# A change to a kernel

A Trainium2 kernel in raw Bass. Each change is traced through the code before it is run; then its result is given, and at the end why.

## The inputs

From the reference program:

~~~python
D_MODEL = 1024
BATCH = 1
SEQ = 512
DEPTH = 1
DEC_BATCH = 8
DEC_SEQ = 8
PAST_LEN = 256
PAGE_SIZE = 128
HEAD_DIM = 64
CONV_DIM = 512
CONV_WIDTH = 3
DIL_PAIRS = ((128, 1), (512, 4), (2048, 16))
DIL_GROUP_HEADS = 4
DIL_HEADS = DIL_GROUP_HEADS * len(DIL_PAIRS)
DIL_DIM = DIL_HEADS * HEAD_DIM
DIL_OUT_DIM = DIL_GROUP_HEADS * HEAD_DIM
DIL_BLOCK = 128
NSA_HEADS = 8
NSA_KV_HEADS = 2
NSA_GROUP = NSA_HEADS // NSA_KV_HEADS
NSA_Q_DIM = NSA_HEADS * HEAD_DIM
NSA_KV_DIM = NSA_KV_HEADS * HEAD_DIM
CMP_BLOCK = 32
CMP_STRIDE = 16
CMP_HIDDEN = 128
SEL_BLOCK = 64
SEL_TOPK = 16
SEL_FORCE = 1000.0
SEL_QCHUNK = 64
NSA_WINDOW = 512
WIN_BLOCK = 128
REL_BUCKETS = 32
REL_MAX_DIST = 2048
N_BIAS_HEADS = DIL_HEADS + NSA_HEADS
N_EXPERTS = 16
N_EXPERT_GROUPS = 4
EXPERTS_PER_GROUP = N_EXPERTS // N_EXPERT_GROUPS
TOP_K = 2
D_EXPERT = 512
MOE_BLOCK = 128
PLE_DIM = 256
DEEPNORM_ALPHA = (2 * DEPTH) ** 0.25
DEEPNORM_BETA = (8 * DEPTH) ** -0.25
LN_EPS = 1e-5
NEG = -1e30
~~~

The reference program's inputs, by name, type and shape:

~~~text
x_prompt: float32 [1, 512, 1024]
x_sample: float32 [8, 8, 1024]
state_conv: float32 [1, 8, 2, 512]
cache_dil_w128: float32 [1, 8, 128, 2, 4, 64]
cache_dil_w512: float32 [1, 8, 256, 2, 4, 64]
cache_dil_w2048: float32 [1, 8, 256, 2, 4, 64]
cache_nsa_win: float32 [1, 8, 256, 2, 2, 64]
cache_nsa_kv: float32 [1, 20, 128, 4, 2, 64]
page_table: int32 [8, 2]
p_prompt: float32 [1, 1, 512, 256]
p_sample: float32 [1, 8, 8, 256]
w_in: float32 [1, 1024, 8216]
conv_w: float32 [1, 3, 512]
cmp_pos: float32 [1, 2, 32, 64]
cmp_w1: float32 [1, 2, 2048, 128]
cmp_w2: float32 [1, 2, 128, 64]
w_branch_conv: float32 [1, 512, 1024]
w_branch_dil: float32 [1, 256, 1024]
w_branch_nsa: float32 [1, 512, 1024]
w_out: float32 [1, 1024, 1024]
ln1_g: float32 [1, 1024]
ln1_b: float32 [1, 1024]
ln2_g: float32 [1, 1024]
ln2_b: float32 [1, 1024]
router_w: float32 [1024, 16]
router_b: float32 [16]
expert_w_gate: float32 [1, 16, 1024, 512]
expert_w_up: float32 [1, 16, 1024, 512]
expert_w_down: float32 [1, 16, 512, 1024]
ple_w_gate: float32 [1, 1024, 1024]
ple_w_proj: float32 [1, 256, 1024]
rel_bias: float32 [32, 20]
~~~

## The kernel

This version passes the check below. Parts that the changes do not touch are left out, as marked.

~~~python
from contextlib import ExitStack
import numpy as np
import concourse.bass as bass
from concourse import mybir
F32 = mybir.dt.float32
I32 = mybir.dt.int32
U32 = mybir.dt.uint32
ALU = mybir.AluOpType
ACT = mybir.ActivationFunctionType
AX_X = mybir.AxisListType.X
P = 128
D = 1024
# ... lines 13 to 19 left out
QT = SEQ // P
# ... lines 21 to 30 left out
CLAMP = 1e29
# ... lines 32 to 54 left out
    for kind, (step, reach) in enumerate([(1, 511), (1, 128), (4, 512), (16, 2048)]):
# ... lines 56 to 114 left out
    if kind in ("dil_q", "nsa_q"):
        return a % 2 == 1
    return kind in ACT_EMPTIES
def owners(tasks, by_act):
    done, out = [0, 0], []
    for kind, a in tasks:
        act = by_act(kind, a)
        done[act] += 1
        out.append((act, done[act]))
    return out, done[1], done[0]
def prompt_pairs():
    return [("dil", c, qt) for c in range(2) for qt in range(QT)] + [("nsa", j, qt) for j in range(4) for qt in range(QT)]
# ... lines 127 to 131 left out
PAIRS_P = prompt_pairs()
N_PAIRS, N_DIL = len(PAIRS_P), QT * 2
UNITS = sample_units()
def segments(unit):
    kind, _, qt = unit
    if kind == "dil":
        return [P * min(2, qt + 1), P * (qt + 1), P * (qt + 1)]
    if kind == "nsa":
        return [PROMPT_CMP, P * (qt + 1), P * (qt + 1)]
    if kind == "sdil":
        return [136, 264, 264]
    return [SAMPLE_CMP, 264, 264]
def first_column(unit, s):
    if unit[0] in ("dil", "sdil"):
        return sum(segments(unit)[:s])
    return (0, 256, 768)[s] if unit[0] == "nsa" else (0, 16, 280)[s]
def key_tiles(unit):
    out = []
    for s, w in enumerate(segments(unit)):
        out += [(s, a, min(P, w - a)) for a in range(0, w, P)]
    return out
def pair_fills(v):
    tiles = key_tiles(PAIRS_P[v])
# ... lines 155 to 168 stand in the diff
            tiles = len(key_tiles(UNITS[u - 2]))
            fills += [("probs", u - 2, f) for f in range((tiles + 3) // 4)]
        if u and begins_half(u):
            fills += [("keys", 4 * UNITS[u][1] + n, f) for n in range(4) for f in range(4)]
        if u >= 4 and UNITS[u - 4][0] == "sdil":
            fills.append(("sums", u - 4, 0))
    return fills
FILLS = fill_plan()
RING = 4
PAIR_FILLS = [x for x in FILLS if x[0] == "pair"]
TILE_ORDER = [QT] + list(range(QT))
PLACE = {i: x for x, i in enumerate(TILE_ORDER)}
def later_tasks():
    t = []
    for c in range(KC):
        for b in range(3):
            t += [("gate", (c, b)), ("branch", (c, b))]
    for x, i in enumerate(TILE_ORDER):
# ... lines 187 to 198 left out
def later_by_act(kind, a):
    return kind in ("gate", "ple_gate", "router", "affinity", "p_T") or (kind == "x1_T" and a[1] == 1)
def emptied_before(owner, n):
    return owner[n]
def kernel_body(nc, A, C, O):
# ... lines 204 to 206 left out
    for n, t in enumerate(proj):
# ... lines 208 to 210 left out
    lat = {t: n for n, t in enumerate(later)}
    fill_at = {f: n for n, f in enumerate(FILLS)}
    f_owner, f_act, f_dve = owners([(k, (w, f)) for k, w, f in FILLS], lambda k, a: k in ("pair", "probs"))
    ring_at = {f: n for n, f in enumerate(PAIR_FILLS)}
# ... lines 215 to 220 left out
    for n, (kind, a) in enumerate(proj):
        if kind in FEATURE or kind == "rows":
            group_done[group_of(kind, a)[0]] = n + 1
    ctx = ExitStack()
    with ctx:
        arena = ctx.enter_context(nc.sbuf_tensor("arena", [P, 53200], F32))
        ps = ctx.enter_context(nc.psum_tensor("ps", [P, 8, 512], F32))
        def sem(name):
            return ctx.enter_context(nc.semaphore(name))
# ... lines 230 to 239 left out
        def dram(name, shape, dt=F32):
            return nc.dram_tensor(name, shape, dt, kind="Internal").ap()
# ... lines 242 to 272 left out
        ring = [view(41464 + 512 * i, 4, P) for i in range(RING)]
# ... lines 274 to 305 left out
        pair_sums = view(21632 + 80 * 14, NT, 4, 6)
# ... lines 307 to 319 left out
        before = view(51968, P)
# ... lines 321 to 326 left out
        nsa_gate = view(52444, NT, 24)
# ... lines 328 to 334 left out
        pair_stat = [[view(52720 + 18 * i + 6 * j, 2, 3) for j in range(3)] for i in range(2)]
# ... lines 336 to 368 left out
        v_out = sem("v_out")
# ... lines 370 to 375 left out
        pair_scored, pair_read, pair_max = sem("pair_scored"), sem("pair_read"), sem("pair_max")
        pair_exp, pair_scaled = sem("pair_exp"), sem("pair_scaled")
        pair_summed, pair_out = sem("pair_summed"), sem("pair_out")
# ... lines 379 to 387 left out
        turned = sem("turned")
        act_turned, dve_turned = sem("act_turned"), sem("dve_turned")
# ... lines 390 to 418 left out
        def pair(n):
# ... lines 420 to 438 left out
            def link(ins):
                count[0] += 1
                ins.then_inc(chain, 1)
                eng.wait_ge(chain, count[0])
# ... lines 443 to 472 left out
        def pair_seg(v, r, s, a, w):
            o = first_column(PAIRS_P[v], s) + a
            return pair_probs[v % 3][:, r, o:o + w]
# ... lines 476 to 480 left out
        def pair_steps(v):
            return 2 * min(v, N_DIL) + 6 * max(0, v - N_DIL)
# ... lines 483 to 486 left out
        def turn_bank(f):
            return ps[:, 4 + f % 2, :]
        def fill_emptied(eng, kind, which, f):
            wait_emptied(eng, f_owner, fill_at[kind, which, f], act_turned, dve_turned)
# ... lines 491 to 514 left out
        def store_rows(eng, name, col, src, w):
            first = QT - O[name + "_prompt"].shape[2] // P
            dst = token_view(name + "_prompt").rearrange("(i p) c -> p i c", p=P)
            eng.dma_start(dst[:, :, col:col + w], vtok[:, first:QT, src:src + w]).then_inc(v_out, 16)
            eng.dma_start(token_view(name + "_sample")[:, col:col + w], vtok[0:NS, QT, src:src + w]).then_inc(v_out, 16)
        @block.sync
        def _(sp):
# ... lines 522 to 589 left out
            def load_keys(n):
                if n >= 3:
                    sp.wait_ge(turned, fill_at["keys", n - 3, 3] + 1)
                keys = k_cache[n % 3]
# ... lines 594 to 606 left out
            sp.wait_ge(pair_read, 6 * N_DIL)
# ... lines 608 to 619 left out
            sp.wait_ge(turned, pair_turned(N_PAIRS - 3))
            load_keys(0)
            load_keys(1)
            sp.wait_ge(pair_read, 6 * N_PAIRS)
# ... lines 624 to 628 left out
            sp.wait_ge(pair_summed, len(PAIR_FILLS))
# ... lines 630 to 658 left out
            sp.wait_ge(later_filled, lat["gate", (1, 2)] + 1)
            sp.dma_start(w_out, A["w_out"][0].rearrange("(k p) c -> p k c", p=P)).then_inc(w_out_in, 16)
            sp.wait_ge(later_filled, lat["gate", (3, 2)] + 1)
# ... lines 662 to 721 left out
        def _(pe):
# ... lines 723 to 728 left out
            def two_halves(n, i, lhs, rhs, chunks):
                part = [token_product(n, i, h, lhs, rhs, chunks) for h in range(2)]
# ... lines 731 to 829 left out
            def pair_scores(v, first, end):
                kind, h, qt = PAIRS_P[v]
                widths = segments(PAIRS_P[v])
                for x in range(first, end):
                    s, r = x // 2, x % 2
                    n, w = 6 * v + x, widths[x // 2]
                    if n >= 4:
                        pe.wait_ge(pair_read, n - 3)
                    rows = slice(r * DH, r * DH + DH)
                    cols = slice(qt * P, qt * P + P)
                    last = (qt + 1) * P
                    if kind == "dil":
                        query, keys = qT[rows, 2 * s + h, cols], kT[rows, 2 * s + h, last - w:last]
                    else:
                        query = qT[rows, 6 + h, cols]
                        keys = kcT[rows, 0:w] if s == 0 else kT[rows, 5 + s, 0:w]
                    nc.tensor.matmul(ps[:, n % 4, 0:w], query, keys, start=True, stop=True).then_inc(pair_scored, 1)
            def pair_turn(v, f):
                n = fill_at["pair", v, f]
                if n >= 2:
                    wait_emptied(pe, f_owner, n - 2, act_turned, dve_turned)
                part = pair_fills(v)[f]
                joint = PAIRS_P[v][0] == "dil"
                for x, (s, a, w) in enumerate(part):
                    pe.wait_ge(pair_scaled, pair_steps(v) + (2 if joint else 2 * s + 2))
                    for r in range(2):
                        mm = nc.tensor.transpose(turn_bank(n)[0:w, (2 * x + r) * P:(2 * x + r + 1) * P],
                                                 pair_seg(v, r, s, a, w), ident)
                mm.then_inc(turned, 1)
            def pair_sums(v, f):
                kind, h, qt = PAIRS_P[v]
                fill_emptied(pe, "pair", v, f)
                if f == 0 and v >= 2:
                    pe.wait_ge(pair_out, v - 1)
                dst = ps[:, 6 + v % 2, :]
                fills = pair_fills(v)
                part = ring[ring_at["pair", v, f] % RING]
                start = (qt + 1) * P - segments(PAIRS_P[v])[0]
                for x, (s, a, w) in enumerate(fills[f]):
                    for r in range(2):
                        if kind == "dil":
                            key = a + (start if s == 0 else 0)
                            c = s * 256 + (2 * h + r) * DH
                            vals = vtok[:, key // P, c:c + DH]
                        elif s == 0:
                            vals = vcp[0:w, r * DH:r * DH + DH]
                        else:
                            c = (SEL_V, WIN_V)[s - 1] + r * DH
                            vals = vtok[:, a // P, c:c + DH]
                        mm = nc.tensor.matmul(dst[r * DH:r * DH + DH, 0:P], vals, part[0:w, 2 * x + r, :],
# ... lines 880 to 885 stand in the diff
                if kind == "sdil":
                    half = h
                    for n in range(4 * half, 4 * half + 4):
                        fill_emptied(pe, "keys", n, 3)
                    pe.wait_ge(new_keys_put, 4 * (half + 1))
                for s, w in enumerate(widths):
                    seg = 3 * u + s
                    if seg >= 4:
                        pe.wait_ge(score_read, seg - 3)
                    dst = ps[:, seg % 4, :]
# ... lines 896 to 902 left out
                    else:
                        for n2 in range(2):
# ... lines 905 to 907 left out
                            keys = kcT[:, c0:c0 + w] if s == 0 else cacheT[n % 4][:, o:o + w]
                            mm = nc.tensor.matmul(dst[64 * n2:64 * n2 + 64, 0:w], q_nsa[:, n, :], keys,
                                                  start=True, stop=True)
                    mm.then_inc(scored, 1)
            def turn(u):
                pe.wait_ge(scaled, u + 1)
                tiles = key_tiles(UNITS[u])
                for f in range((len(tiles) + 3) // 4):
                    n = fill_at["probs", u, f]
                    if n >= 2:
                        wait_emptied(pe, f_owner, n - 2, act_turned, dve_turned)
                    for x, (s, a, w) in enumerate(tiles[4 * f:4 * f + 4]):
                        mm = nc.tensor.transpose(turn_bank(n)[0:w, x * P:(x + 1) * P],
                                                 probs_of(u, s, a, w), ident)
                    mm.then_inc(turned, 1)
            def turn_keys(n):
                pe.wait_ge(k_in[n % 3], 96 * (n // 3 + 1))
                keys = k_cache[n % 3]
                for f in range(4):
                    m = fill_at["keys", n, f]
                    wait_emptied(pe, f_owner, m - 2, act_turned, dve_turned)
# ... lines 929 to 934 left out
                    for x, c in enumerate(cols):
                        mm = nc.tensor.transpose(turn_bank(m)[:, x * P:(x + 1) * P], keys[:, c:c + P], ident)
                    mm.then_inc(turned, 1)
            def sums(u):
                kind, h, qt = UNITS[u]
# ... lines 940 to 943 left out
                dst = ps[:, 6 + u % 2, :]
                pT_u = probsT[u % 2]
                first, final = 0, len(tiles) - 1
                if kind == "sdil":
# ... lines 948 to 951 left out
                    for x, (s, a, w) in enumerate(tiles):
# ... lines 953 to 960 left out
                else:
                    for n2 in range(2):
                        n = 2 * h + n2
                        pe.wait_ge(nsa_v_in[n], 80)
                        for x, (s, a, w) in enumerate(tiles):
# ... lines 966 to 972 left out
                            mm = nc.tensor.matmul(dst[:, 64 * n2:64 * n2 + 64], vals,
                                                  pT_u[0:w, x, 64 * n2:64 * n2 + 64], start=(x == first), stop=(x == final))
                mm.then_inc(summed, 1)
            def turn_sums(u):
                m = fill_at["sums", u, 0]
                wait_emptied(pe, f_owner, m - 2, act_turned, dve_turned)
                pe.wait_ge(out_read, u + 1)
                for pr in range(2):
# ... lines 981 to 1001 stand in the diff
            pe.wait_ge(pair_read, 6 * N_PAIRS)
            pe.wait_ge(pair_out, N_PAIRS)
            for u in range(len(UNITS) + 3):
                if u < len(UNITS) and not begins_half(u):
                    scores(u)
                if 2 <= u < len(UNITS) + 2:
                    turn(u - 2)
# ... lines 1009 to 1018 left out
            for n, (kind, a) in enumerate(later):
                if n >= 4:
                    wait_emptied(pe, l_owner, n - 4, act_later, dve_later)
                if kind == "gate":
# ... lines 1023 to 1068 left out
                elif kind in ("ple_gate", "ple_proj"):
                    gate = kind == "ple_gate"
                    if gate:
# ... lines 1072 to 1075 left out
                    lhs, w, chunks = (x1T, ple_w, KC) if gate else (pT, ple_p, 2)
# ... lines 1077 to 1183 left out
        def _(act):
            link = chained(act, act_chain)
            for n, (kind, a) in enumerate(proj):
# ... lines 1187 to 1189 left out
                if kind == "x_T":
# ... lines 1191 to 1193 left out
                    last = nc.scalar.copy(xT[:, 4 * h:4 * h + 4, i * P:i * P + m], src)
                elif kind == "conv_c":
                    last = nc.scalar.copy(halves(conv_tmp[:, a]), pair(n)[:, :, 0:HALF])
                elif kind == "u_T":
                    last = nc.scalar.copy(u_rows[0:18], bank(n, 0)[0:18, :])
                elif kind == "cmp":
# ... lines 1200 to 1202 left out
                    link(nc.scalar.copy(halves(cmp_rows[:, a]), pair(n)[:, :, 0:HALF]))
                    for dst, src in pair_pieces(a, 0, cmp_rows[:, a, 0:SEQ]):
                        last = nc.scalar.copy(dst, src)
# ... lines 1206 to 1209 left out
                elif kind in ("dil_q", "nsa_q"):
                    c = a + (6 if kind == "nsa_q" else 0)
                    last = nc.scalar.mul(halves(qT[:, c]), pair(n)[:, :, 0:HALF], -SCALE)
                elif kind == "dil_k":
                    last = nc.scalar.copy(halves(kT[:, a]), pair(n)[:, :, 0:HALF])
                elif kind == "hidden":
                    if a == 0:
                        act.wait_ge(dve_emptied, p_owner[at["conv_b", 3]][1])
                    for g in range(2):
                        c0 = (NCMP + 1) * g
                        b = gelu_b[:, 2 * a + g:2 * a + g + 1]
                        link(nc.scalar.copy(b, bank(n, 0)[:, c0 + NCMP:c0 + NCMP + 1]))
                        last = nc.scalar.activation(hidden[:, 2 * a + g, 0:NCMP - 1], bank(n, 0)[:, c0:c0 + NCMP - 1],
                                                    ACT.Gelu_apprx_tanh, bias=b)
                last.then_inc(act_emptied, 1)
            proj_all_emptied(act)
            nc.scalar.activation(nsa_gate[:, 0:QT, :], vtok[:, 0:QT, GATES:VW], ACT.Sigmoid)
# ... lines 1227 to 1259 stand in the diff
                    act.wait_ge(max_ready, u // 3 + 1)
                else:
                    act.wait_ge(score_read, 3 * u + 3)
                top, joint_top, total, _ = stat[u % 2]
                least = joint_top if joint else top
                for s, w in enumerate([sum(segments(UNITS[u]))] if joint else segments(UNITS[u])):
                    seg = probs_of(u, s, 0, w)
                    last = nc.scalar.activation(seg, seg, ACT.Exp, bias=least[:, s:s + 1], scale=-1.0,
                                                accum_out=total[:, s:s + 1])
                last.then_inc(exp_ready, 1)
            def take_turned(u):
                tiles = key_tiles(UNITS[u])
                for f in range((len(tiles) + 3) // 4):
                    n = fill_at["probs", u, f]
                    act.wait_ge(turned, n + 1)
                    if u >= 2:
                        act.wait_ge(summed, u - 1)
                    part = tiles[4 * f:4 * f + 4]
                    x = 0
                    while x < len(part):
                        y = x
                        while y < len(part) and part[y][2] == part[x][2]:
                            y += 1
                        w = part[x][2]
                        last = nc.scalar.copy(probsT[u % 2][0:w, 4 * f + x:4 * f + y, :],
# ... lines 1285 to 1295 stand in the diff
                if u < len(UNITS):
                    exponentials(u)
            def root(i):
                act.wait_ge(var_ready, i + 1)
                m = token_rows(TILE_ORDER[i] if i < NT else i - NT)
                nc.scalar.activation(lnsd[0:m, 1:2], lnsd[0:m, 0:1], ACT.Sqrt).then_inc(sqrt_ready, 1)
            for n, (kind, a) in enumerate(later):
                if kind == "mix":
# ... lines 1304 to 1308 left out
                if kind == "gate":
# ... lines 1310 to 1315 left out
                    last = nc.scalar.activation(halves(sig[x % 2]), pair(n)[:, :, 0:HALF], ACT.Sigmoid)
                elif kind == "x1_T":
# ... lines 1318 to 1320 left out
                    last = nc.scalar.copy(x1T[:, 4 * h:4 * h + 4, i * P:i * P + m], src)
                elif kind == "p_T":
                    m = token_rows(a)
                    last = nc.scalar.copy(pT[:, :, a * P:a * P + m], bank(n, 0)[:, 0:2 * m].rearrange("p (k t) -> p k t", k=2))
                elif kind == "router":
                    last = nc.scalar.copy(halves(router_parts), pair(n)[:, :, 0:HALF])
# ... lines 1327 to 1338 left out
            def take_x(s):
                return nc.scalar.copy(xgT[s][:, 0:4, :], ps[:, 0, :].rearrange("p (k t) -> p k t", k=4))
            def take_y(s):
                return nc.scalar.copy(y_exp[s][:, 0:512], ps[:, 5, :])
            def expert_step(q, s, last=False):
# ... lines 1344 to 1348 left out
                nc.scalar.activation(silu, ps[:, 2, :], ACT.Silu).then_inc(silu_done, 1)
# ... lines 1350 to 1372 left out
            with act.If(most > P):
                with act.Fori(1, N_BLOCK - N_EXP + 1) as b:
# ... lines 1375 to 1377 left out
                    nc.scalar.activation(silu, ps[:, 2, :], ACT.Silu).then_inc(over["silu"], 1)
# ... lines 1379 to 1387 left out
        def _(dve):
# ... lines 1389 to 1395 left out
            for n, (kind, a) in enumerate(proj):
# ... lines 1397 to 1404 left out
                elif kind == "bias_row":
                    last = v.tensor_scalar(bias_rows[0:20, a, :].rearrange("p (h c) -> p h c", h=2), pair(n)[0:20, :, 0:320],
                                           -1.0, None, ALU.mult)
# ... lines 1408 to 1412 left out
                elif kind == "conv_h":
# ... lines 1414 to 1416 left out
                    v.tensor_tensor(uext_flat[:, a, 2:2 + HALF], bank(n, 0)[:, 0:HALF], conv_tmp[:, a, 0:HALF], ALU.mult)
                    v.tensor_tensor(uext_flat[:, a, 2 + HALF:2 + SEQ], bank(n, 1)[:, 0:SEQ - HALF],
                                    conv_tmp[:, a, HALF:SEQ], ALU.mult)
                    link(v.tensor_tensor(sample_u[a][:, :, 2:10],
                                         bank(n, 1)[:, SEQ - HALF:HALF].rearrange("p (s t) -> p s t", s=NSEQ),
                                         conv_tmp[:, a, SEQ:TOK].rearrange("p (s t) -> p s t", s=NSEQ), ALU.mult))
# ... lines 1423 to 1428 left out
                    for j in range(3):
                        w = conv_w[:, a, j:j + 1]
                        u_p, u_s = uext_flat[:, a, j:j + SEQ], sample_u[a][:, :, j:j + TNEW]
                        if j == 0:
                            v.tensor_scalar(y_p, u_p, w, None, ALU.mult)
                            link(v.tensor_scalar(y_s, u_s, w, None, ALU.mult))
                        else:
                            v.scalar_tensor_tensor(out=y_p, in0=u_p, scalar=w, in1=y_p, op0=ALU.mult, op1=ALU.add)
                            ins = v.scalar_tensor_tensor(out=y_s, in0=u_s, scalar=w, in1=y_s, op0=ALU.mult, op1=ALU.add)
# ... lines 1438 to 1441 left out
                elif kind == "conv_b":
                    if a == 0:
                        dve.wait_ge(dve_emptied, p_owner[at["conv_h", 3]][1])
                    last = v.tensor_tensor(halves(yconvT[:, a]), pair(n)[:, :, 0:HALF], halves(conv_tmp[:, a]), ALU.mult)
# ... lines 1446 to 1449 left out
                elif kind == "cmp":
                    last = v.tensor_copy(halves(kT[:, 6]), pair(n)[:, :, 0:HALF])
# ... lines 1452 to 1461 left out
                elif kind in ("dil_q", "nsa_q"):
                    c = a + (6 if kind == "nsa_q" else 0)
                    last = v.tensor_scalar(halves(qT[:, c]), pair(n)[:, :, 0:HALF], -SCALE, None, ALU.mult)
# ... lines 1465 to 1471 left out
                elif kind == "cmp_v":
                    if a == 0:
                        last = v.tensor_copy(vcp[0:PROMPT_CMP], bank(n, 0)[0:PROMPT_CMP, 0:P])
                    else:
                        last = v.tensor_copy(vcs[0:SAMPLE_CMP].rearrange("p (h s) c -> p h (s c)", h=2), pair(n)[0:SAMPLE_CMP])
                last.then_inc(dve_emptied, 1)
            proj_all_emptied(dve)
            def pair_table(v, r, s, w):
                kind, h, qt = PAIRS_P[v]
# ... lines 1481 to 1519 stand in the diff
                dst = ydilT if kind == "dil" else ynsaT
                nc.vector.tensor_copy(dst[:, h, qt * P:(qt + 1) * P], ps[:, 6 + v % 2, 0:P]).then_inc(pair_out, 1)
            def take_keys(n):
                for f in range(4):
                    m = fill_at["keys", n, f]
                    dve.wait_ge(turned, m + 1)
                    dst = cache_key_rows(n, f)
                    w = 2 * dst.shape[2]
                    v.tensor_copy(dst, turn_bank(m)[:, 0:w].rearrange("p (r c) -> p r c", r=2)).then_inc(dve_turned, 1)
            def table(u, s, w):
                kind, h, qt = UNITS[u]
# ... lines 1531 to 1534 left out
            def biased_scores(u):
                if u >= 3:
                    tiles = key_tiles(UNITS[u - 3])
                    dve.wait_ge(turned, fill_at["probs", u - 3, (len(tiles) - 1) // 4] + 1)
                top, joint_top, _, _ = stat[u % 2]
                for s, w in enumerate(segments(UNITS[u])):
                    dve.wait_ge(scored, 3 * u + s + 1)
                    ins = v.tensor_tensor_reduce(probs_of(u, s, 0, w), ps[:, (3 * u + s) % 4, 0:w],
                                                 table(u, s, w), 1.0, CLAMP, ALU.add, ALU.min, top[:, s:s + 1])
                    ins.then_inc(score_read, 1)
                if UNITS[u][0] == "sdil":
                    dve.wait_ge(score_read, 3 * u + 3)
                    v.tensor_reduce(joint_top[:, 0:1], top, AX_X, ALU.min).then_inc(max_ready, 1)
            def scale_probs(u):
                kind, h, qt = UNITS[u]
                _, _, total, scale = stat[u % 2]
                dve.wait_ge(exp_ready, u + 1)
                joint = kind == "sdil"
                if joint:
                    link(v.reciprocal(scale[:, 0:1], total[:, 0:1]))
                else:
                    link(v.tensor_scalar(total, total, TINY, None, ALU.max))
                    link(v.reciprocal(scale, total))
                    link(v.tensor_tensor(scale, scale, gate_s[:, h, :], ALU.mult))
                for s, w in enumerate([sum(segments(UNITS[u]))] if joint else segments(UNITS[u])):
                    seg = probs_of(u, s, 0, w)
                    last = v.tensor_scalar(seg, seg, scale[:, s:s + 1], None, ALU.mult)
                last.then_inc(scaled, 1)
            def take_sums(u):
                kind, h, qt = UNITS[u]
                dve.wait_ge(summed, u + 1)
                src = ps[:, 6 + u % 2, :]
# ... lines 1567 to 1575 left out
            def take_turned_sums(u):
                m = fill_at["sums", u, 0]
                dve.wait_ge(turned, m + 1)
                for pr in range(2):
                    for x in range(2):
                        rows = slice(x * DH, x * DH + DH)
                        got = turn_bank(m)[rows, 128 * pr:128 * pr + 128].rearrange("p (n h t) -> p n h t", n=4, h=4)
                        c0 = SEQ + 4 * UNITS[u][1] * TNEW
                        last = v.tensor_copy(ydilT[rows, pr, c0:c0 + 32].rearrange("p (n t) -> p n t", n=4),
                                             got[:, :, 2 * pr + x, :])
                last.then_inc(dve_turned, 1)
# ... lines 1587 to 1606 stand in the diff
            dve.wait_ge(turned, pair_turned(N_PAIRS - 1))
            dve.wait_ge(sample_tables_in, 16 * 14)
            dve.wait_ge(gates_in, 128)
            for u in range(len(UNITS) + 4):
                if u and begins_half(u):
                    scale_probs(u - 1)
                    for n in range(4, 8):
                        take_keys(n)
# ... lines 1615 to 1622 left out
            def row_statistics(i, x):
# ... lines 1624 to 1628 left out
                v.tensor_scalar(lnsd[0:m, 0:1], lnmv[0:m, 1:2], LN_EPS, None, ALU.add).then_inc(var_ready, 1)
            def layer_norm(i, x):
# ... lines 1631 to 1633 left out
                link(v.reciprocal(lnsd[0:m, 2:3], lnsd[0:m, 1:2]))
                link(v.tensor_scalar(x[0:m], x[0:m], lnmv[0:m, 0:1], lnsd[0:m, 2:3], ALU.subtract, ALU.mult))
                link(v.tensor_tensor(x[0:m], x[0:m], ln[0:m, 0, :], ALU.mult))
                return v.tensor_tensor(x[0:m], x[0:m], ln[0:m, 1, :], ALU.add)
            def experts_of_group(i):
                return routing(i).rearrange("p t (g x) -> p t g x", g=4)
            def first_best(mask, values):
                best = tmp1[:, 0:NT]
                wide = best.unsqueeze(2).broadcast_to([P, NT, 16])
                places = ramp[:, 0:16].unsqueeze(1).broadcast_to([P, NT, 16])
                link(v.tensor_reduce(best, values, AX_X, ALU.max))
                link(v.tensor_tensor(mask, values, wide, ALU.is_equal))
                link(v.tensor_tensor(mask, mask, places, ALU.mult))
                link(v.tensor_reduce(best, mask, AX_X, ALU.max))
                link(v.tensor_tensor(mask, mask, wide, ALU.is_equal))
            def choose_experts():
                aff, score, masked, first, second, both, tmp = (routing(k) for k in range(7))
                later_emptied(dve, "affinity", 0)
                link(v.tensor_tensor(score, aff, router_b.unsqueeze(1).broadcast_to([P, NT, 16]), ALU.add))
                sg = experts_of_group(1)
                for o, x in ((0, 0), (3, 1), (5, 2)):
                    n = 3 - x
                    ins = v.tensor_tensor(pair_sums[:, :, :, o:o + n], sg[:, :, :, x + 1:4],
                                          sg[:, :, :, x:x + 1].broadcast_to([P, NT, 4, n]), ALU.add)
                link(ins)
                link(v.tensor_reduce(group_score, pair_sums, AX_X, ALU.max))
                best = tmp1[:, 0:NT]
                wide = best.unsqueeze(2).broadcast_to([P, NT, 4])
                link(v.tensor_reduce(best, group_score, AX_X, ALU.max))
                link(v.tensor_tensor(group_hot, group_score, wide, ALU.is_equal))
                link(v.tensor_tensor(group_hot, group_hot, ramp[:, 16:20].unsqueeze(1).broadcast_to([P, NT, 4]), ALU.mult))
                link(v.tensor_reduce(best, group_hot, AX_X, ALU.max))
                link(v.tensor_tensor(group_hot, group_hot, wide, ALU.is_equal))
                hot4 = group_hot.unsqueeze(3).broadcast_to([P, NT, 4, 4])
                v.tensor_tensor(experts_of_group(2), sg, hot4, ALU.mult)
                link(v.tensor_scalar(experts_of_group(6), hot4, -NEG, NEG, ALU.mult, ALU.add))
                link(v.tensor_tensor(masked, masked, tmp, ALU.add))
                first_best(first, masked)
                link(v.scalar_tensor_tensor(out=masked, in0=first, scalar=2 * NEG, in1=masked, op0=ALU.mult, op1=ALU.add))
                first_best(second, masked)
                link(v.tensor_tensor(both, first, second, ALU.add))
                ins = v.memset(both[64:P, QT, :], 0.0)
                ins.then_inc(chosen, 1)
                for j, hot_j in enumerate((first, second)):
                    link(v.tensor_tensor(tmp, aff, hot_j, ALU.mult))
                    link(v.tensor_reduce(gates2[:, j, :], tmp, AX_X, ALU.add))
                link(v.tensor_tensor(best, gates2[:, 0, :], gates2[:, 1, :], ALU.add))
                link(v.reciprocal(best, best))
                link(v.tensor_tensor(gates2, gates2, best.unsqueeze(1).broadcast_to([P, 2, NT]), ALU.mult))
            def place_tokens(n):
                _, _, _, first, second, _, tmp, rank, blk, row, entry = (routing(k) for k in range(11))
                link(v.tensor_copy(rank, bank(n, 0)[:, 0:16 * NT].rearrange("p (i e) -> p i e", e=16)))
                link(v.tensor_scalar(blk, rank, float(P), None, ALU.is_ge))
                for x in range(2, BIG_BLOCKS):
                    link(v.scalar_tensor_tensor(out=blk, in0=rank, scalar=float(x * P), in1=blk, op0=ALU.is_ge, op1=ALU.add))
                spread = lambda c0: ramp[:, c0:c0 + 16].unsqueeze(1).broadcast_to([P, NT, 16])
                link(v.tensor_tensor(row, rank, spread(20), ALU.add))
                link(v.scalar_tensor_tensor(out=row, in0=blk, scalar=float((N_EXP - 1) * P), in1=row, op0=ALU.mult, op1=ALU.add))
                link(v.scalar_tensor_tensor(out=entry, in0=rank, scalar=float(N_BLOCK), in1=spread(36), op0=ALU.mult, op1=ALU.add))
# ... lines 1693 to 1769 left out
            def expert_step(q, s, last=False):
# ... lines 1771 to 1777 left out
                v.tensor_tensor(h_tok, silu, ps[:, 3, :], ALU.mult).then_inc(h_ready, 1)
# ... lines 1779 to 1799 left out
            with dve.If(most > P):
                with dve.Fori(1, N_BLOCK - N_EXP + 1) as b:
# ... lines 1802 to 1805 left out
                    v.tensor_tensor(h_tok, silu, ps[:, 3, :], ALU.mult).then_inc(over["h"], 1)
# ... lines 1807 to 1810 left out
            def gain(i):
# ... lines 1812 to 1818 left out
                v.tensor_tensor(x, x, ln[0:token_rows(i), 3, :], ALU.add).then_inc(last_combined, 1)
            for i in range(NT):
# ... lines 1821 to 1824 left out
                v.tensor_tensor(xh, xh, pair(i)[0:m], ALU.add).then_inc(added, 1)
# ... lines 1826 to 1831 left out
                v.scalar_tensor_tensor(out=lnsd[0:m, 3:4], in0=lnmv[0:m, 0:1], scalar=-1.0, in1=lnsd[0:m, 2:3],
                                       op0=ALU.mult, op1=ALU.mult).then_inc(rstd_ready, 1)
            gain(NT - 1)
        @block.gpsimd
        def _(pool):
# ... lines 1837 to 1883 left out
            pool.dma_start(gates_d, nsa_gate[0:NS, QT, :]).then_inc(gates_out, 16)
# ... lines 1885 to 1891 left out
            for n in range(NSEQ):
                if n < 4:
                    pool.wait_ge(pair_scored, 6 * N_PAIRS)
# ... lines 1895 to 1900 left out
                if n == 3:
                    pool.wait_ge(pair_read, 6 * N_PAIRS)
# ... lines 1903 to 1906 left out
                    pool.wait_ge(pair_summed, len(PAIR_FILLS))
# ... lines 1908 to 1947 left out
            def shift(i):
                pool.wait_ge(gained, i + 1)
                nc.gpsimd.tensor_tensor(res[:, i, :], res[:, i, :], ln[:, 3, :], ALU.add).then_inc(combined, 1)
# ... lines 1951 to 1960 left out
            with pool.If(most > P):
                with pool.Fori(1, N_BLOCK - N_EXP + 1) as b:
# ... lines 1963 to 1966 left out
                    spare = zeros_i[:, 1:2].bitcast(F32)
# ... lines 1968 to 1979 left out
            pool.wait_ge(v_out, 160)
# ... lines 1981 to 1989 left out
def build(nc, inputs):
    arrays, A, C, O = {}, {}, {}, {}
    for group, values in ((A, inputs), (C, shape_constants())):
        for name, value in values.items():
            a = np.ascontiguousarray(value)
            arrays[name + "_dram"] = a
            group[name] = nc.dram_tensor(name + "_dram", a.shape, mybir.dt.from_np(a.dtype), kind="ExternalInput").ap()
# ... lines 1997 to 2007 left out
~~~

## The check

Each version is built for the chip and then run in the instruction-level simulator with its race detector on. The run must end, and the outputs must be finite and agree with the reference within bounds. A version can fail by a data race, a semaphore race, a deadlock, NaN or inf, wrong values, a read of memory that it has not written, or a refusal by the build. The simulator fills memory that was never written with NaN and refuses most reads of bytes that still belong to an earlier tile.

## Change 1, to the kernel above

~~~diff
--- before.py
+++ after.py
@@ -155,14 +155,24 @@
     if PAIRS_P[v][0] == "nsa":
         return [tiles[:1]] + [tiles[x:x + 2] for x in range(1, len(tiles), 2)]
     return [tiles[x:x + 2] for x in range(0, len(tiles), 2)]
+def pair_part(v, part):
+    fills = pair_fills(v)
+    if PAIRS_P[v][0] == "dil":
+        group = [min(f // 2, 2) for f in range(len(fills))]
+    else:
+        group = [0 if f == 0 else max(s for s, _, _ in fill) for f, fill in enumerate(fills)]
+    return [f for f, g in enumerate(group) if g == part]
+def turned_pairs(step):
+    pairs = [step - 2] if 2 <= step < N_DIL + 2 else []
+    return pairs + ([step - 1] if N_DIL < step <= N_PAIRS else [])
 def begins_half(u):
     return u < len(UNITS) and UNITS[u][0] == "sdil"
 def fill_plan():
     fills = []
-    for v in range(N_PAIRS):
-        if v == N_PAIRS - 1:
+    for step in range(N_PAIRS + 1):
+        if step == N_PAIRS:
             fills += [("keys", n, f) for n in range(2) for f in range(4)]
-        fills += [("pair", v, f) for f in range(len(pair_fills(v)))]
+        fills += [("pair", v, f) for part in range(3) for v in turned_pairs(step) for f in pair_part(v, part)]
     fills += [("keys", n, f) for n in range(2, 4) for f in range(4)]
     for u in range(len(UNITS) + 3):
         if 2 <= u < len(UNITS) + 2:
@@ -880,6 +890,14 @@
                                               start=(f == 0 and x == 0),
                                               stop=(f == len(fills) - 1 and x == len(fills[f]) - 1))
                 mm.then_inc(pair_summed, 1)
+            def turn_part(step, part):
+                for v in turned_pairs(step):
+                    for f in pair_part(v, part):
+                        pair_turn(v, f)
+            def sum_part(step, part):
+                for v in turned_pairs(step):
+                    for f in pair_part(v, part):
+                        pair_sums(v, f)
             def scores(u):
                 kind, h, qt = UNITS[u]
                 widths = segments(UNITS[u])
@@ -981,21 +999,26 @@
                     mm = nc.tensor.transpose(turn_bank(m)[:, pr * P:(pr + 1) * P], sum_rows[:, pr * P:(pr + 1) * P], ident)
                 mm.then_inc(turned, 1)
             pair_scores(0, 0, 4)
-            for v in range(N_PAIRS + 1):
-                if v < N_PAIRS:
-                    pair_scores(v, 4, 6)
-                if v + 1 < N_PAIRS:
-                    pair_scores(v + 1, 0, 4)
-                if v == N_PAIRS:
+            for step in range(N_PAIRS + 1):
+                if step < N_PAIRS:
+                    pair_scores(step, 4, 6)
+                if step == N_PAIRS:
                     turn_keys(0)
                     turn_keys(1)
-                if v:
-                    fills = len(pair_fills(v - 1))
-                    for f in range(fills + 2):
-                        if f < fills:
-                            pair_turn(v - 1, f)
-                        if f >= 2:
-                            pair_sums(v - 1, f - 2)
+                turn_part(step, 0)
+                sum_part(step - 1, 2)
+                if step + 1 < N_PAIRS:
+                    pair_scores(step + 1, 0, 2)
+                turn_part(step, 1)
+                sum_part(step, 0)
+                if step < N_DIL + 2:
+                    turn_part(step, 2)
+                if step + 1 < N_PAIRS:
+                    pair_scores(step + 1, 2, 4)
+                sum_part(step, 1)
+                if step >= N_DIL + 2:
+                    turn_part(step, 2)
+            sum_part(N_PAIRS, 2)
             turn_keys(2)
             turn_keys(3)
             pe.wait_ge(queries_built, 1)
@@ -1227,33 +1250,31 @@
             nc.scalar.activation(nsa_gate[0:NS, QT, :].rearrange("p (h b) -> p b h", b=3),
                                  vtok[0:NS, QT, GATES:VW].rearrange("p (b h) -> p b h", b=3),
                                  ACT.Sigmoid).then_inc(gates_ready, 1)
-            def pair_exponentials(v):
-                kind, _, _ = PAIRS_P[v]
+            def joint_exponential(v, r):
                 top, total, spare = pair_stat[v % 2]
-                widths = segments(PAIRS_P[v])
-                if kind == "dil":
-                    least = spare[:, :, 2:3]
-                    act.wait_ge(pair_max, v + 1)
-                    for r in range(2):
-                        seg = pair_seg(v, r, 0, 0, sum(widths))
-                        nc.scalar.activation(seg, seg, ACT.Exp, bias=least[:, r, :], scale=-1.0,
-                                             accum_out=total[:, r, 0:1]).then_inc(pair_exp, 1)
-                    return
-                for s, w in enumerate(widths):
-                    for r in range(2):
-                        act.wait_ge(pair_read, 6 * v + 2 * s + r + 1)
-                        seg = pair_seg(v, r, s, 0, w)
-                        nc.scalar.activation(seg, seg, ACT.Exp, bias=top[:, r, s:s + 1], scale=-1.0,
-                                             accum_out=total[:, r, s:s + 1]).then_inc(pair_exp, 1)
-            def take_pair(v):
-                for f, part in enumerate(pair_fills(v)):
-                    n, x = fill_at["pair", v, f], ring_at["pair", v, f]
-                    act.wait_ge(turned, n + 1)
-                    if x >= RING:
-                        act.wait_ge(pair_summed, x - RING + 1)
-                    w, wide = part[0][2], 2 * len(part)
-                    nc.scalar.copy(ring[x % RING][0:w, 0:wide, :],
-                                   turn_bank(n)[0:w, 0:wide * P].rearrange("p (a q) -> p a q", q=P)).then_inc(act_turned, 1)
+                seg = pair_seg(v, r, 0, 0, sum(segments(PAIRS_P[v])))
+                act.wait_ge(pair_max, v + 1)
+                nc.scalar.activation(seg, seg, ACT.Exp, bias=spare[:, r, 2:3], scale=-1.0,
+                                     accum_out=total[:, r, 0:1]).then_inc(pair_exp, 1)
+            def segment_exponential(v, s, r):
+                top, total, _ = pair_stat[v % 2]
+                seg = pair_seg(v, r, s, 0, segments(PAIRS_P[v])[s])
+                act.wait_ge(pair_read, 6 * v + 2 * s + r + 1)
+                nc.scalar.activation(seg, seg, ACT.Exp, bias=top[:, r, s:s + 1], scale=-1.0,
+                                     accum_out=total[:, r, s:s + 1]).then_inc(pair_exp, 1)
+            def take_pair(v, f):
+                part = pair_fills(v)[f]
+                n, x = fill_at["pair", v, f], ring_at["pair", v, f]
+                act.wait_ge(turned, n + 1)
+                if x >= RING:
+                    act.wait_ge(pair_summed, x - RING + 1)
+                w, wide = part[0][2], 2 * len(part)
+                nc.scalar.copy(ring[x % RING][0:w, 0:wide, :],
+                               turn_bank(n)[0:w, 0:wide * P].rearrange("p (a q) -> p a q", q=P)).then_inc(act_turned, 1)
+            def take_part(step, part):
+                for v in turned_pairs(step):
+                    for f in pair_part(v, part):
+                        take_pair(v, f)
             def exponentials(u):
                 joint = UNITS[u][0] == "sdil"
                 if joint:
@@ -1285,11 +1306,30 @@
                                               turn_bank(n)[0:w, x * P:y * P].rearrange("p (a q) -> p a q", q=P))
                         x = y
                     last.then_inc(act_turned, 1)
-            for v in range(N_PAIRS + 1):
-                if v < N_PAIRS:
-                    pair_exponentials(v)
-                if v:
-                    take_pair(v - 1)
+            for step in range(N_PAIRS + 1):
+                joint = 1 <= step <= N_DIL
+                apart = N_DIL <= step < N_PAIRS
+                if joint:
+                    joint_exponential(step - 1, 0)
+                take_part(step - 1, 2)
+                if joint:
+                    joint_exponential(step - 1, 1)
+                if apart:
+                    for r in range(2):
+                        segment_exponential(step, 0, r)
+                take_part(step, 0)
+                if apart:
+                    for r in range(2):
+                        segment_exponential(step, 1, r)
+                halves_of_part = [(v, f) for v in turned_pairs(step) for f in pair_part(v, 1)]
+                for x, (v, f) in enumerate(halves_of_part):
+                    take_pair(v, f)
+                    if apart and x < 2:
+                        segment_exponential(step, 2, x)
+                if apart:
+                    for r in range(min(2, len(halves_of_part)), 2):
+                        segment_exponential(step, 2, r)
+            take_part(N_PAIRS, 2)
             for u in range(len(UNITS) + 2):
                 if u >= 2:
                     take_turned(u - 2)
@@ -1481,39 +1521,39 @@
                 if kind == "dil":
                     return tab_dil0[:, 2 * h + r, 256 - w:256] if s == 0 else tab_dil[:, s - 1, 2 * h + r, 512 - w:512]
                 return unseen[:, qt, :] if s == 0 else tab_nsa[:, 4 * r + h, 512 - w:512]
-            def pair_biased(v):
-                if v >= 3:
+            def pair_biased(v, s):
+                if v >= 3 and s == 0:
                     dve.wait_ge(turned, pair_turned(v - 3))
                 top, _, spare = pair_stat[v % 2]
-                least = spare[:, :, 2:3]
-                for s, w in enumerate(segments(PAIRS_P[v])):
-                    for r in range(2):
-                        n = 6 * v + 2 * s + r
-                        dve.wait_ge(pair_scored, n + 1)
-                        v_out = pair_seg(v, r, s, 0, w)
-                        nc.vector.tensor_tensor_reduce(v_out, ps[:, n % 4, 0:w], pair_table(v, r, s, w), 1.0, CLAMP,
-                                                       ALU.add, ALU.min, top[:, r, s:s + 1]).then_inc(pair_read, 1)
-                if PAIRS_P[v][0] == "dil":
+                w = segments(PAIRS_P[v])[s]
+                for r in range(2):
+                    n = 6 * v + 2 * s + r
+                    dve.wait_ge(pair_scored, n + 1)
+                    v_out = pair_seg(v, r, s, 0, w)
+                    nc.vector.tensor_tensor_reduce(v_out, ps[:, n % 4, 0:w], pair_table(v, r, s, w), 1.0, CLAMP,
+                                                   ALU.add, ALU.min, top[:, r, s:s + 1]).then_inc(pair_read, 1)
+                if PAIRS_P[v][0] == "dil" and s == 2:
                     dve.wait_ge(pair_read, 6 * v + 6)
-                    nc.vector.tensor_reduce(least, top, AX_X, ALU.min).then_inc(pair_max, 1)
-            def pair_scale(v):
-                kind, h, qt = PAIRS_P[v]
+                    nc.vector.tensor_reduce(spare[:, :, 2:3], top, AX_X, ALU.min).then_inc(pair_max, 1)
+            def joint_scale(v):
                 _, total, scale = pair_stat[v % 2]
-                widths = segments(PAIRS_P[v])
                 dve.wait_ge(pair_exp, pair_steps(v + 1))
-                if kind == "dil":
-                    link(nc.vector.reciprocal(scale[:, :, 0:1], total[:, :, 0:1]))
-                    for r in range(2):
-                        seg = pair_seg(v, r, 0, 0, sum(widths))
-                        nc.vector.tensor_scalar(seg, seg, scale[:, r, 0:1], None, ALU.mult).then_inc(pair_scaled, 1)
-                    return
+                link(nc.vector.reciprocal(scale[:, :, 0:1], total[:, :, 0:1]))
+                for r in range(2):
+                    seg = pair_seg(v, r, 0, 0, sum(segments(PAIRS_P[v])))
+                    nc.vector.tensor_scalar(seg, seg, scale[:, r, 0:1], None, ALU.mult).then_inc(pair_scaled, 1)
+            def segment_scales(v):
+                _, total, scale = pair_stat[v % 2]
+                dve.wait_ge(pair_exp, pair_steps(v + 1))
                 link(nc.vector.tensor_scalar(total, total, TINY, None, ALU.max))
                 link(nc.vector.reciprocal(scale, total))
-                for s, w in enumerate(widths):
-                    for r in range(2):
-                        gate = nsa_gate[:, qt, 8 * s + 4 * r + h:8 * s + 4 * r + h + 1]
-                        seg = pair_seg(v, r, s, 0, w)
-                        nc.vector.tensor_scalar(seg, seg, scale[:, r, s:s + 1], gate, ALU.mult, ALU.mult).then_inc(pair_scaled, 1)
+            def scale_segment(v, s):
+                _, h, qt = PAIRS_P[v]
+                scale = pair_stat[v % 2][2]
+                for r in range(2):
+                    gate = nsa_gate[:, qt, 8 * s + 4 * r + h:8 * s + 4 * r + h + 1]
+                    seg = pair_seg(v, r, s, 0, segments(PAIRS_P[v])[s])
+                    nc.vector.tensor_scalar(seg, seg, scale[:, r, s:s + 1], gate, ALU.mult, ALU.mult).then_inc(pair_scaled, 1)
             def take_pair_sums(v):
                 kind, h, qt = PAIRS_P[v]
                 dve.wait_ge(pair_summed, pair_added(v))
@@ -1587,20 +1627,32 @@
             dve.wait_ge(gates_ready, 1)
             dve.wait_ge(dil_tables_in, 48)
             dve.wait_ge(u_out, 32)
-            for x in range(N_PAIRS + 1):
-                if x == N_DIL:
+            for step in range(N_PAIRS + 1):
+                if step == N_DIL:
                     dve.wait_ge(nsa_tables_in, 16)
-                if x < N_PAIRS:
-                    pair_biased(x)
-                if x >= 2:
-                    take_pair_sums(x - 2)
-                if x == N_PAIRS:
+                apart = step > N_DIL
+                if step < N_PAIRS:
+                    pair_biased(step, 0)
+                if apart:
+                    segment_scales(step - 1)
+                    scale_segment(step - 1, 0)
+                if step < N_PAIRS:
+                    pair_biased(step, 1)
+                if apart:
+                    scale_segment(step - 1, 1)
+                elif step:
+                    joint_scale(step - 1)
+                for done in turned_pairs(step - 1):
+                    take_pair_sums(done)
+                if step < N_PAIRS:
+                    pair_biased(step, 2)
+                if apart:
+                    scale_segment(step - 1, 2)
+                if step == N_PAIRS:
                     dve.wait_ge(queries_built, 1)
                     dve.wait_ge(keys_kept, 1)
                     take_keys(0)
                     take_keys(1)
-                if x:
-                    pair_scale(x - 1)
             take_keys(2)
             take_keys(3)
             take_pair_sums(N_PAIRS - 1)
~~~

### Trace

1. Hunks, in the diff's order.
- Plan: `pair_part` splits a pair's fills into parts 0 to 2. `turned_pairs(step)` names the pairs turned in a step. `fill_plan` now runs over steps, with keys 0 and 1 at the start of step N_PAIRS. This moves `fill_at`, `ring_at` and `f_owner`.
- PE: adds `turn_part` and `sum_part`.
- PE main loop: touches score banks 0-3, turn banks 4-5, sum banks 6-7, `turned`, `pair_summed`.
- ACT helpers: `joint_exponential`, `segment_exponential`, `take_pair(v, f)`, `take_part`.
- ACT main loop.
- DVE helpers: `pair_biased(v, s)`, `joint_scale`, `segment_scales`, `scale_segment`.
- DVE main loop, including the places of `take_pair_sums` and `take_keys`.

2. Plan numbers. With SEQ 512, QT is 4, N_DIL 8 and N_PAIRS 24. Step 2 gives [0], step 8 [6], step 9 [7, 8], step 10 [9], step 23 [22], step 24 [23]. Every pair appears once. A dil pair at qt 3 has 10 tiles and 5 fills, grouped 0,0,1,1,2. An nsa pair at qt 0 has fills in groups 0 and 2; qt 1: 0,1,2; qt 2: 0,1,2,2; qt 3: 0,1,1,2,2. Every fill falls in exactly one part.

3. Does PE turn in the order of FILLS? Each step issues `turn_part` 0, 1, 2, with keys 0 and 1 first at step 24, which matches `fill_plan`. Sums run as part 2 of the step before, then 0, then 1, which is ring order. `pair_turned` and `pair_added` are left out; they must cover a pair's last turn and last sum. The order itself matches.

4. Score banks. `pair_scores(0, 0, 4)`, then (0,4,6), (1,0,2), (1,2,4) keep n rising. n = 4 waits for `pair_read` 1, which frees bank 0. At step 8, scores 54 and 55 wait for 51 and 52, which `pair_biased(8, 1)` supplies before `joint_scale(7)`. Scores 56 and 57 wait for 53 and 54 from `pair_biased(8, 2)`. No two live scores share a bank.

5. Statistics and probs. Could the later exponentials overwrite live statistics in `pair_stat[v % 2]`? For a dil pair, ACT waits `pair_max` v+1, and `joint_scale(v)` waits `pair_exp` at `pair_steps(v + 1)` before `pair_biased(v + 2, 0)` can write. The reciprocal is linked, so `total` has been read before ACT sees the later `pair_max`. For nsa, `segment_scales(v)` is linked before `pair_biased(v + 2, 0)`, whose `pair_read` gates ACT. The probs buffer is held by `dve.wait_ge(turned, pair_turned(v - 3))`: pair 10 waits for pair 7, turned at step 9.

6. The joint step 9. Fills come as 7f0, 7f1, 8f0, then 7f2, 7f3, then 7f4, 8f1; call the first ring index b. 7f3 needs 8f0 emptied; that take needs sums up to b-1, all issued at step 8 or before. The take of 7f3 at index b+4 needs sum b+1, issued by `sum_part(9, 0)`. There 8f0 waits `pair_out` 7, and DVE takes pair 6 in step 9 after `scale_segment(8, 1)`. Pair 6 has no part 2, so its sums ended in PE step 8. 7f4 waits for 7f2 and 8f1 for 7f3, both obtainable. Sum banks are 7 and 6, so the two accumulations do not clear each other's bits: the Trainium skill's PSUM page limits the clear to one bank and the quadrants written.

7. A middle nsa step, 15 (pair 14). DVE `take_pair_sums(13)` stands before `pair_biased(15, 2)` and needs part 2 of pair 13, which PE issues as `sum_part(14, 2)` right after `turn_part(15, 0)`. `turn_part(15, 0)` needs only `scale_segment(14, 0)` and 13f1 emptied, which ACT does in step 14; `sum_part(14, 2)` needs 13f2, emptied by ACT's leading `take_part(14, 2)`. That take needs no later sum. So the step proceeds; pair 13's sums now finish inside the next PE step, one placement later than the old code.

8. The last step, 24. Does that late sum still precede what DVE must do for the keys? PE, in order:
- no scores, since step is N_PAIRS;
- `turn_keys(0)`, then `turn_keys(1)`;
- `turn_part(24, 0)`;
- `sum_part(23, 2)`, which is pair 22, part 2.
Pair 22 is nsa with j 3, qt 2, so its part 2 holds f2 and f3, neither yet summed.

DVE, in order:
- `segment_scales(23)`, `scale_segment(23, 0)`, `scale_segment(23, 1)`;
- `for done in turned_pairs(step - 1): take_pair_sums(done)`, which is pair 22, opening with `dve.wait_ge(pair_summed, pair_added(v))`;
- `scale_segment(23, 2)`;
- `take_keys(0)`, `take_keys(1)`.

9. Walk `turn_keys(0)`. For f = 0 and 1, `wait_emptied(pe, f_owner, m - 2, ...)` names pair 22's f2 and f3, emptied by ACT's `take_part(23, 2)` at the top of ACT step 24. f2 and f3 sit at ring places whose reuse needs only sums already issued (f3 is the fourth fill of pair 22). So f0 and f1 of keys 0 are turned. For f = 2, m - 2 is keys 0 f0. Its owner is DVE, since only "pair" and "probs" go to ACT. PE waits for `dve_turned`, incremented in `take_keys(0)`.

10. `take_keys(0)` comes after `take_pair_sums(22)` on DVE's queue, which the Trainium skill's PSUM page states is strict FIFO. That call waits for `pair_summed` through pair 22 f3, which only `sum_part(23, 2)` provides, and PE issues that after both `turn_keys`. PE waits on DVE and DVE on PE. In the old loop, pair 22's sums all ran at iteration 23, before `turn_keys(0)` at iteration 24, so the same DVE wait was already met.

11. Could the left-out definition break the cycle? `pair_added(22)` would have to stop short of pair 22's last two fills, and then bank 6 would be read with an unfinished sum. Whether it is formed from `ring_at` or a running total, at pair 22 it gives the same count, since only pairs 7 and 8 interleave. ACT has no part in the loop: its `take_pair` of pair 23 waits on turns that PE never reaches.

12. Other places. New operands are the same views on the same engines, so no refusal appears. The exponential interleave with `halves_of_part` of length 0, 1 or 2 issues each (2, r) exactly once. Nothing earlier than step 24 stops the run on the printed lines.

13. Weighing. The cycle of steps 8 to 10 holds on every schedule, because both queues are in program order and the waits have fixed counts. No earlier race was found. The forecast is a hang at the keys' third turn in step 24.

Verdict before the run: it deadlocks (chance of passing: 4 in 100).

### Result

The version deadlocked.

~~~text
DeadlockException: Deadlock detected!
simulate(): machine quiescent with 24 timeline(s) still parked — deadlock:
  core 0 I-3277: parked on SemWait { wait: SyncWait { sync_type: semaphore, id: 172, ant_name: Some("dve_turned"), wait_mode: sem_ge_imm, wait_value: Some(1), wait_reg: None }, receive_overhead_ns: 29 }
  core 0 I-5761: parked on SemWait { wait: SyncWait { sync_type: semaphore, id: 170, ant_name: Some("turned"), wait_mode: sem_ge_imm, wait_value: Some(88), wait_reg: None }, receive_overhead_ns: 4 }
  core 0 I-584: parked on SemWait { wait: SyncWait { sync_type: semaphore, id: 159, ant_name: Some("pair_summed"), wait_mode: sem_ge_imm, wait_value: Some(84), wait_reg: None }, receive_overhead_ns: 0 }
  core 0 I-6915: parked on SemWait { wait: SyncWait { sync_type: semaphore, id: 159, ant_name: Some("pair_summed"), wait_mode: sem_ge_imm, wait_value: Some(79), wait_reg: None }, receive_overhead_ns: 7 }
[cut]
~~~

## Why change 1 failed

Another version passed the same check. Against the failing version:

~~~diff
--- before.py
+++ after.py
@@ -170,9 +170,10 @@
 def fill_plan():
     fills = []
     for step in range(N_PAIRS + 1):
-        if step == N_PAIRS:
-            fills += [("keys", n, f) for n in range(2) for f in range(4)]
-        fills += [("pair", v, f) for part in range(3) for v in turned_pairs(step) for f in pair_part(v, part)]
+        for part in range(3):
+            fills += [("pair", v, f) for v in turned_pairs(step) for f in pair_part(v, part)]
+            if step == N_PAIRS and part == 0:
+                fills += [("keys", n, f) for n in range(2) for f in range(4)]
     fills += [("keys", n, f) for n in range(2, 4) for f in range(4)]
     for u in range(len(UNITS) + 3):
         if 2 <= u < len(UNITS) + 2:
@@ -1002,11 +1003,11 @@
             for step in range(N_PAIRS + 1):
                 if step < N_PAIRS:
                     pair_scores(step, 4, 6)
+                turn_part(step, 0)
+                sum_part(step - 1, 2)
                 if step == N_PAIRS:
                     turn_keys(0)
                     turn_keys(1)
-                turn_part(step, 0)
-                sum_part(step - 1, 2)
                 if step + 1 < N_PAIRS:
                     pair_scores(step + 1, 0, 2)
                 turn_part(step, 1)
~~~

The cycle is between PE and DVE at step 24 (`step == N_PAIRS`).

PE issues `turn_keys(0)` before `sum_part(step - 1, 2)`. Once the keys are loaded (`k_in`), key fills f0 and f1 need only pair 22's last two fills emptied, which ACT does. Fill f2 needs keys 0 f0 emptied, and DVE is its owner. That matches the wait for `dve_turned` 1.

DVE reaches `take_keys(0)` only after `take_pair_sums(22)`, which matches the wait for `pair_summed` 79. Pairs 0 to 22 hold 79 fills of the 84. The last two are pair 22's f2 and f3, summed by the `sum_part(23, 2)` that PE has not reached.

The wait for `turned` 88 is likely ACT at pair 23's first fill, planned at 79 + 8 = 87. The wait for 84 is a bystander. The message prints values, not engines, so these pairings are likely.

In the first kernel `turn_keys(0)` was safe, because all of pair 22's sums were issued one iteration earlier.

The second hunk issues `turn_part(step, 0)` and `sum_part(step - 1, 2)` before the keys. The first hunk moves the keys in `fill_plan` to match that order. Together they cure the cycle.

A chip would hang too (not run): the code's waits are unsatisfiable, which the Trainium skill's "Debugging Trainium Hangs" lists as a hang cause.

The trace in hindsight. The forecast was right. Steps 8 to 10 decided it: `sum_part(23, 2)` stands behind both `turn_keys`, while `take_pair_sums` of pair 22 stands ahead of `take_keys(0)`.

Recounted: pair 22's fills are 75 to 78, keys 0 f0 and f1 are 79 and 80, so m - 2 names 77 and 78, which are f2 and f3 as step 9 says.

Steps 3 and 11 rested on the left-out `pair_turned` and `pair_added`. The printed 79 agrees with step 11's count for the second, and the printed 88 fits step 11's account of ACT. The pass of the other version supports the joint step 9 and the exponential interleave, in the simulator only.

To carry over. When a software pipeline defers part of one item's work into the next step, recheck the last step: work inserted there that waits on another engine must not precede the deferred work which that engine's in-order queue waits for first.
